# A change to a kernel

A Trainium2 kernel in Tile for eight cores. Each change is traced through the code before it is run; then its result is given, and at the end why.

## The inputs

From the reference program:

~~~python
D_MODEL = 1024
BATCH = 1
SEQ = 512
DEPTH = 1
N_META = 16
BLOCK = 128
N_PAD = BLOCK - N_META
EPS = 1e-6
N_BRANCH = 4
SB_DIM = 64
SB_HEADS = D_MODEL // 128
SB_W = SB_HEADS * SB_DIM
RET_QK = 64
RET_V = 128
RET_HEADS = D_MODEL // 256
RET_QK_W = RET_HEADS * RET_QK
RET_V_W = RET_HEADS * RET_V
RW_DIM = 64
RW_HEADS = D_MODEL // 128
RW_W = RW_HEADS * RW_DIM
RW_W_LORA = 64
RW_A_LORA = 64
RW_V_LORA = 32
RW_G_LORA = 128
RW_IN = 3 * RW_W + RW_W_LORA + RW_A_LORA + RW_G_LORA
RW_LN_EPS = 64e-5
SW_DIM = 64
SW_QH = D_MODEL // 128
SW_KVH = SW_QH // 4
SW_G = SW_QH // SW_KVH
SW_Q_W = SW_QH * SW_DIM
SW_KV_W = SW_KVH * SW_DIM
WINDOW = 128
D_FF = 4 * D_MODEL
IN_SIZES = (SB_W, SB_W, SB_W,
            RET_QK_W, RET_QK_W, RET_V_W, RET_V_W,
            RW_IN,
            SW_Q_W, SW_KV_W, SW_KV_W,
            N_BRANCH * D_MODEL)
N_IN = 3 * SB_W + 2 * RET_QK_W + 2 * RET_V_W + RW_IN + SW_Q_W + 2 * SW_KV_W + N_BRANCH * D_MODEL
~~~

The reference program's inputs, by name, type and shape, before any split over the cores:

~~~text
x: bfloat16 [1, 512, 1024]
meta: bfloat16 [16, 1024]
norm1_g: bfloat16 [1, 1024]
w_in: bfloat16 [1, 1024, 9728]
rw_mu: bfloat16 [1, 1792]
rw_w0: bfloat16 [1, 512]
rw_w2: bfloat16 [1, 64, 512]
rw_a0: bfloat16 [1, 512]
rw_a2: bfloat16 [1, 64, 512]
rw_g2: bfloat16 [1, 128, 512]
rw_kk: bfloat16 [1, 512]
rw_ka: bfloat16 [1, 512]
rw_rk: bfloat16 [1, 8, 64]
rw_ln_g: bfloat16 [1, 512]
rw_ln_b: bfloat16 [1, 512]
rw_v0: bfloat16 [0, 512]
rw_v1: bfloat16 [0, 1024, 32]
rw_v2: bfloat16 [0, 32, 512]
sw_qn_g: bfloat16 [1, 64]
sw_kn_g: bfloat16 [1, 64]
sw_sink: bfloat16 [1, 8]
p_sb: bfloat16 [1, 512, 1024]
p_ret: bfloat16 [1, 512, 1024]
p_rw: bfloat16 [1, 512, 1024]
p_sw: bfloat16 [1, 512, 1024]
w_o: bfloat16 [1, 1024, 1024]
norm2_g: bfloat16 [1, 1024]
w_up: bfloat16 [1, 1024, 4096]
w_down: bfloat16 [1, 4096, 1024]
~~~

## The kernel

This version passes the check below. Parts that the changes do not touch are left out, as marked.

~~~python
from contextlib import contextmanager
import numpy as np
import ml_dtypes
import concourse.bass as bass
import concourse.tile as tile
from concourse import mybir
BF = mybir.dt.bfloat16
F32 = mybir.dt.float32
F16 = mybir.dt.float16
U16 = mybir.dt.uint16
I32 = mybir.dt.int32
A = mybir.AluOpType
AF = mybir.ActivationFunctionType
AX = mybir.AxisListType
ALL8 = ("core_a", "core_b", "hbm")
GROUPS = [list(range(8))]
C0 = -0.5 * float(np.exp(-0.5))
NEG = -1.0e30
def input_shard_spec():
    last = (None, None, ALL8)
    vec = (None, ALL8)
    return {
        "rw_w0": vec, "rw_a0": vec, "rw_kk": vec, "rw_ka": vec, "rw_ln_g": vec, "rw_ln_b": vec,
        "rw_w2": last, "rw_a2": last, "rw_g2": last, "rw_rk": (None, ALL8, None),
        "sw_sink": vec,
        "p_sb": last, "p_ret": last, "p_rw": last, "p_sw": last,
        "w_up": last, "w_down": (None, None, ("core_b", "hbm")),
    }
# ... lines 29 to 67 left out
def build(tc, ins, outs, dbg=None):
# ... lines 69 to 81 left out
    with tc.sbuf_pool(name="sb", bufs=1) as P, tc.psum_pool(name="ps", bufs=1) as PP:
        def sb(shape, dt, name, tag=None, bufs=1):
            return P.tile(shape, dt, name=name, tag=tag or name, bufs=bufs)
        cnt = [0]
        def pair(tag="B"):
            return bank(tag=tag + "0"), bank(tag=tag + "1")
        def bank(dt=F32, tag="bank"):
            cnt[0] += 1
            return PP.tile([128, 512] if dt == F32 else [128, 1024], dt, name=f"pk{cnt[0]}", tag=tag, bufs=2 if tag == "bank" else 1)
        turn = [0]
        def any_bank(dt=F32):
            turn[0] += 1
            return bank(dt, ("bank", "mix", "B0", "B1", "bank", "rwk", "A0", "A1")[turn[0] % 8])
        pinned = [False]
        last = [None]
        def behind(ins, prev):
            tc.add_manual_dep(ins.ins, prev.ins.name, mybir.DependencyInfo(mybir.DependencyClass.NoSync, mybir.DependencyReason.DATA), reason="order")
        def pin(ins):
            if pinned[0]:
                if last[0] is not None:
                    behind(ins, last[0])
                last[0] = ins
            return ins
        def mm(out, lhsT, rhs, start=True, stop=True):
            return pin(nc.tensor.matmul(out, lhsT, rhs, start=start, stop=stop))
        def tp(out, in_, idn):
            return pin(nc.tensor.transpose(out, in_, idn))
        @contextmanager
        def later(n=3000):
            was = pinned[0]
            pinned[0] = False
            with tc.high_priority(offset=-n):
                yield
            pinned[0] = was
        dma = nc.sync.dma_start
        onesb = sb([128, 1], BF, "onesb")
        nc.vector.memset(onesb[:], 1.0)
        warm = sb([128, 1], BF, "warm")
        nc.scalar.activation(warm[:], onesb[:], AF.Tanh)
        wz = sb([128, 512], BF, "wz")
        nc.vector.memset(wz[:], 0.0)
        pwz = bank(tag="mix")
        for i in range(18):
            nc.tensor.matmul(pwz[:], wz[:, 0:128], wz[:], start=True, stop=True)
        X = sb([128, 4, 1024], BF, "X")
        FR = sb([128, 4, 1024], BF, "FR")
        XM = sb([128, 1024], BF, "XM")
        nc.vector.memset(XM[:], 0.0)
        xr = ins["x"][0].rearrange("(b p) d -> p b d", p=128)
        dma(X[:, 0], xr[:, 0])
        dma(XM[112:128, :], ins["meta"][:, :])
        G1B = sb([128, 8], BF, "G1B")
        nc.scalar.dma_start(G1B[:], ins["norm1_g"][0].rearrange("(k p) -> p k", p=128))
        dma(X[:, 1], xr[:, 1])
        CB = sb([128, 640], BF, "CB")
        ident = CB[:, 0:128]
        mask4 = CB[:, 128:640]
        nc.scalar.dma_start(ident, d_cb[:, 0:128])
        dma(X[:, 2], xr[:, 2])
        dma(X[:, 3], xr[:, 3])
        wi = ins["w_in"][0].rearrange("(k p) n -> p k n", p=128)
        WZ = sb([128, 8, 640], BF, "WZ")
        WT = sb([128, 8, 512], BF, "WT")
        WG = sb([128, 8, 4, 128], BF, "WG")
        WV2 = sb([128, 8, 64], BF, "WV2")
        def wseg(dst, off):
            dma(dst, wi[:, :, bass.ds(off, dst.shape[-1])])
        PV = sb([128, 16], BF, "PV")
        PL = sb([128, 16], BF, "PL")
        PF = sb([128, 16], F32, "PF")
        nc.vector.memset(PV[:], 0.0)
        nc.vector.memset(PL[:], 0.0)
        mu = ins["rw_mu"][0]
        def pcol(q, t, c, lo, hi, src):
            q(t[lo:hi, c:c + 1], src.unsqueeze(1))
        sd = nc.scalar.dma_start
        gp = nc.gpsimd.dma_start
        W2X = sb([65, 64], BF, "W2X")
        A2X = sb([128, 64], BF, "A2X")
        pcol(gp, PV, 1, 0, 128, mu[1536:1664])
        pcol(gp, PV, 4, 0, 64, ins["rw_a0"][0])
        pcol(gp, PV, 5, 0, 64, ins["rw_kk"][0])
        pcol(gp, PV, 6, 0, 64, ins["rw_ka"][0])
        sd(W2X[0:64, :], ins["rw_w2"][0])
        sd(W2X[64:65, :], ins["rw_w0"][:, :])
        sd(A2X[64:128, :], ins["rw_a2"][0])
        dma(WZ[:, :, 128:384], wi[:, :, 4608:4864])
        pcol(dma, PV, 0, 0, 64, mu[bass.ds(pid * 64, 64)])
        pcol(dma, PV, 0, 64, 128, mu[bass.ds(pid * 64 + 512, 64)])
        wseg(WZ[:, :, 0:64], pid * 64 + 3072)
        wseg(WZ[:, :, 64:128], pid * 64 + 3584)
        TM = sb([128, 2, 129], F32, "TM")
        dma(TM[:], d_tm[:, :].rearrange("p (a t) -> p a t", a=2))
        CSX = sb([65, 2, 129], BF, "CSX")
        dma(CSX[64:65], d_cs[:, :].rearrange("p (a t) -> p a t", a=2))
        dma(mask4, d_cb[:, 128:640])
        wseg(WT[:, :, 448:512], pid * 64 + 4096)
        BR = sb([128, 4, 64], BF, "BR")
        dma(BR[:, 0], mu[bass.ds(pid * 64 + 1024, 64)].partition_broadcast(128))
        CM = sb([128, 7, 2, 64], U16, "CM")
        dma(CM[:], d_cm[:, :].rearrange("p (l a t) -> p l a t", l=7, a=2))
        wseg(WZ[:, :, 512:576], pid * 64)
        wseg(WZ[:, :, 576:640], pid * 64 + 512)
        wseg(WZ[:, :, 384:448], (pid // 2) * 64 + 1536)
        wseg(WZ[:, :, 448:512], (pid // 2) * 64 + 1792)
        DEC = sb([128, 528], F32, "DEC")
        for q in range(2):
            dma(DEC[64 * q:64 * q + 64, :], d_dec[bass.ds(pid, 1), q, :][0].partition_broadcast(64))
        wseg(WT[:, :, 0:64], pid * 64 + 1024)
        wseg(WT[:, :, 64:128], (pid // 4) * 64 + 5504)
        wseg(WT[:, :, 128:192], pid * 64 + 2048)
        wseg(WT[:, :, 192:256], (pid // 4) * 64 + 5376)
        wseg(WT[:, :, 256:320], pid * 64 + 4864)
        wseg(WT[:, :, 320:384], pid * 64 + 2560)
        RM = sb([128, 8], F32, "RM")
        dma(RM[:], d_rm[bass.ds(pid, 1), :][0].partition_broadcast(128))
        SWB = sb([128, 288], F32, "SWB")
        IDF = sb([128, 128], F16, "IDF")
        dma(IDF[:], d_id[:, :])
        dma(SWB[:], d_bias[bass.ds(pid, 1), :, :][0])
        for b in range(4):
            wseg(WG[:, :, b], pid * 128 + 5632 + 1024 * b)
        PW = sb([128, 2, 8, 128], BF, "PW")
        for p0, j0, n in ((0, 0, "p_sb"), (64, 0, "p_ret"), (64, 1, "p_rw"), (0, 1, "p_sw")):
            dma(PW[p0:p0 + 64, j0], ins[n][0].rearrange("(r p) n -> p r n", p=64))
        XO = sb([64, 1024], BF, "XO")
        dma(XO[:], ins["x"][0, bass.ds(pid * 64, 64), :])
        WU = sb([128, 8, 512], BF, "WU")
        dma(WU[:], ins["w_up"][0].rearrange("(k p) n -> p k n", p=128))
        WD = sb([128, 32, 256], BF, "WD")
        PM = sb([128, 8], F32, "PM")
        mh = sb([128, 16], F32, "mh")
        nc.gpsimd.memset(mh[:], -0.5)
        hT = sb([128, 8, 641], BF, "hT")
        nc.gpsimd.memset(hT[:, :, 0:113], 0.0)
        th = sb([65, 640], BF, "th")
        nc.gpsimd.memset(th[:], 0.0)
        nc.gpsimd.memset(th[64:65, :], 1.0)
        ssx = sb([128, 5], F32, "ssx")
        junk = FR[:, 3]
        rsx = sb([128, 5], F32, "rsx")
        pinned[0] = True
        hc = {}
        pza = zt_ps = None
        hi_ = {}
        def h_stat(c):
            src = XM[:] if c == 0 else X[:, c - 1]
            nc.scalar.activation(junk, src, AF.Square, accum_out=ssx[:, c:c + 1])
            v = nc.gpsimd.tensor_scalar(out=ssx[:, c:c + 1], in0=ssx[:, c:c + 1], scalar1=1.0 / 1024, scalar2=1e-6, op0=A.mult, op1=A.add)
            if c:
                behind(v, pw_[0])
            pw_[0] = nc.gpsimd.tensor_tensor(out=rsx[:, c:c + 1], in0=ssx[:, c:c + 1], in1=mh[:, 0:1], op=A.pow)
            return pw_[0]
        pw_ = [None]
        dve = [None]
        def in_turn(ins):
            if dve[0] is not None:
                behind(ins, dve[0])
            dve[0] = ins
            return ins
        DG = {}
        def h_diag(c):
            D = DG[c] = sb([128, 128], BF, f"diag{c}", f"swt{c}" if c < 4 else "rkp")
            hi_[c] = in_turn(nc.vector.tensor_scalar(out=D[:], in0=ident, scalar1=rsx[:, c:c + 1], scalar2=None, op0=A.mult))
        def h_block(c):
            H = XM[:] if c == 0 else X[:, c - 1]
            D = DG[c]
            n, lo = (16, 112) if c == 0 else (128, 0)
            for q in range(1 if c == 0 else 2):
                ks = range(8) if c == 0 else range(4 * q, 4 * q + 4)
                pt = bank(tag=("bank", "bank")[q] if c % 2 else ("mix", "rwk")[q])
                for i, k in enumerate(ks):
                    mm(pt[:, i * n:i * n + n], H[:, k * 128:(k + 1) * 128], D[:, lo:128])
                t0 = 1 + 128 * c + lo
                if EV[c][q]:
                    for i, k in enumerate(ks):
                        nc.scalar.activation(hT[:, k, t0:t0 + n], pt[:, i * n:i * n + n], AF.Identity, scale=G1[:, k:k + 1])
                else:
                    pv = pt[:, 0:n * len(ks)].rearrange("p (k t) -> p k t", t=n)
                    in_turn(nc.vector.tensor_tensor(out=hT[:, ks[0]:ks[-1] + 1, t0:t0 + n], in0=pv, in1=G1[:, ks[0]:ks[-1] + 1].unsqueeze(2).to_broadcast([128, len(ks), n]), op=A.mult))
        EV = ((0,), (0, 0), (0, 1), (0, 1), (0, 1))
        SEQ = "d0 d1 h0 d2 h1 d3 h2 w0 d4 h3 w1 h4 w2 r0 r1 w3 r2 w4 r3 r4".split()
        G1 = sb([128, 8], F32, "G1")
        nc.gpsimd.tensor_copy(G1[:], G1B[:])
        def z_block(ps, col, c):
            main, meta = ps
            o = meta[:, 0:16] if c == 0 else main[:, 128 * c - 128:128 * c]
            lo, hi = (113, 129) if c == 0 else (128 * c + 1, 128 * c + 129)
            for k in range(8):
                mm(o, WZ[:, k, col:col + 128], hT[:, k, lo:hi], start=(k == 0), stop=(k == 7))
        pwa = pair("A")
        prk = pair("B")
        h_stat(0)
        for step in SEQ:
            c = int(step[1])
            if step[0] == "d":
                if c < 4:
                    lastpow = h_stat(c + 1)
                h_diag(c)
            elif step[0] == "h":
                h_block(c)
            elif step[0] == "w":
                z_block(pwa, 128, c)
            else:
                z_block(prk, 0, c)
        lasth = hi_[4]
        with tc.issue_after(lastpow.ins):
            pcol(gp, PL, 0, 0, 128, mu[1664:1792])
            pcol(gp, PL, 1, 0, 64, ins["rw_rk"][0, 0])
            gp(BR[:, 1], ins["rw_ln_g"][0].partition_broadcast(128))
            gp(BR[:, 2], ins["rw_ln_b"][0].partition_broadcast(128))
            pcol(gp, PL, 2, 0, 64, ins["sw_qn_g"][0])
            pcol(gp, PL, 3, 0, 64, ins["sw_kn_g"][0])
            gp(BR[:, 3, 0:1], ins["sw_sink"][0].partition_broadcast(128))
            G2 = sb([128, 64], BF, "G2")
            gp(G2[:], ins["rw_g2"][0])
            N2 = sb([128, 8], BF, "N2")
            gp(N2[:], ins["norm2_g"][0].rearrange("(k p) -> p k", p=128))
            onesf = sb([128, 528], F32, "onesf")
            nc.gpsimd.memset(onesf[:], 1.0)
            KR = sb([64, 5, 2, 128], BF, "KR")
            BK = sb([64, 5, 2, 128], BF, "BK")
            sqk = sb([64, 640], BF, "sqk")
            rkp = sb([64, 640], BF, "rkp")
            for tt in (KR, BK):
                nc.gpsimd.memset(tt[:, 0, :, 0:112], 0.0)
            nc.gpsimd.memset(sqk[:, 0:112], 0.0)
            nc.gpsimd.memset(rkp[:, 0:112], 0.0)
            T = sb([128, 5, 128], BF, "T")
            TT = sb([128, 5, 128], BF, "TT")
            XS = sb([128, 5, 128], BF, "XS")
            nc.gpsimd.memset(XS[:], 0.0)
            for tt in (T, TT):
                nc.gpsimd.tensor_copy(tt[:], ident.unsqueeze(1).to_broadcast([128, 5, 128]))
        def shift_mix(ps, m, m1, out):
            main, meta = ps
            t = sb([128, 528], F32, f"smt{cnt[0]}", "smt", 2)
            nc.scalar.activation(t[:, 0:16], meta[:, 0:16], AF.Identity, scale=m1)
            nc.scalar.activation(t[:, 16:528], main[:], AF.Identity, scale=m1)
            nc.vector.tensor_copy(out[:, 0:1], t[:, 0:1])
            nc.vector.scalar_tensor_tensor(out=out[:, 1:17], in0=meta[:, 0:16], scalar=m, in1=t[:, 1:17], op0=A.mult, op1=A.add)
            nc.vector.scalar_tensor_tensor(out=out[:, 17:528], in0=main[:, 0:511], scalar=m, in1=t[:, 17:528], op0=A.mult, op1=A.add)
        with tc.issue_after(lasth.ins):
            nc.vector.tensor_copy(PF[:], PV[:])
            nc.vector.tensor_scalar(out=PM[:, 0:3], in0=PF[:, 0:3], scalar1=-1.0, scalar2=1.0, op0=A.mult, op1=A.add)
            nc.vector.tensor_scalar(out=PM[:, 3:5], in0=PF[:, 3:5], scalar1=0.5, scalar2=None, op0=A.mult)
            nc.vector.tensor_scalar(out=PM[:, 5:6], in0=PF[:, 6:7], scalar1=0.5, scalar2=None, op0=A.mult)
            nc.vector.tensor_scalar(out=PM[:, 6:7], in0=PF[:, 6:7], scalar1=-0.5, scalar2=1.0, op0=A.mult, op1=A.add)
            wv2f = sb([128, 64], BF, "wv2f")
            WV1 = sb([128, 8, 64], BF, "WV1")
            nc.vector.tensor_scalar(out=wv2f[:], in0=BR[:, 0], scalar1=-1.0, scalar2=1.0, op0=A.mult, op1=A.add)
            nc.vector.tensor_tensor(out=WV2[:], in0=WT[:, :, 448:512], in1=BR[:, 0].unsqueeze(1).to_broadcast([128, 8, 64]), op=A.mult)
            nc.vector.tensor_tensor(out=WV1[:], in0=WT[:, :, 448:512], in1=wv2f[:].unsqueeze(1).to_broadcast([128, 8, 64]), op=A.mult)
        VR = sb([128, 5, 64], BF, "VR")
        V4 = sb([128, 5, 192], BF, "V4")
        QK = sb([128, 5, 128], F32, "QK")
        QH = sb([128, 5, 128], F16, "QH")
        sbg = sb([128, 4, 64], BF, "sbg")
        tbg = sb([128, 4, 64], F32, "tbg")
        GT = sb([128, 4, 512], BF, "GT")
        YT = sb([128, 2, 512], BF, "YT")
        YP = ((0, 0), (64, 0), (64, 1), (0, 1))
        flipped = {}
        def flip(src, bidx, tag="mix"):
            pt = bank(BF, tag)
            for i in range(4):
                flipped[bidx] = tp(pt[0:64, i * 128:i * 128 + 128], src[:, i], ident)
            p0, j0 = YP[bidx]
            nc.scalar.copy(YT[p0:p0 + 64, j0], pt[0:64, 0:512])
        def rv():
            pv_ = bank()
            for c in range(5):
                for k in range(8):
                    mm(pv_[:, c * 64:c * 64 + 64], hT[:, k, 1 + c * 128:129 + c * 128], WV1[:, k], start=(k == 0), stop=False)
                    if k % 4 == 3:
                        yield
                for k in range(8):
                    mm(pv_[:, c * 64:c * 64 + 64], hT[:, k, c * 128:128 + c * 128], WV2[:, k], start=False, stop=(k == 7))
                    if k % 4 == 3:
                        yield
            nc.scalar.copy(VR[:], pv_[:, 0:320].rearrange("p (c e) -> p c e", c=5))
        def zt(ps, col):
            main, meta = ps
            for k in range(8):
                mm(meta[:, 0:16], WZ[:, k, col:col + 128], hT[:, k, 113:129], start=(k == 0), stop=(k == 7))
            yield
            for k in range(8):
                mm(main[:], WZ[:, k, col:col + 128], hT[:, k, 129:641], start=(k == 0), stop=(k == 7))
                yield
        def tok(c):
            pw = bank()
            n = 384 if c else 256
            for k in range(8):
                mm(pw[:, 0:n], hT[:, k, 1 + c * 128:129 + c * 128], WT[:, k, 0:n], start=(k == 0), stop=(k == 7))
                yield
            m = 128 if c else 64
            nc.scalar.copy(V4[:, c], pw[:, 0:192])
            nc.scalar.copy(QK[:, c, 0:m], pw[:, 192:192 + m])
            if c > 0:
                nc.scalar.activation(tbg[:, c - 1], pw[:, 320:384], AF.Tanh, scale=0.5)
                nc.vector.scalar_tensor_tensor(out=sbg[:, c - 1], in0=tbg[:, c - 1], scalar=1.0, in1=pw[:, 320:384], op0=A.add, op1=A.mult)
        def gate(b):
            pz = bank()
            for k in range(8):
                o = mm(pz[:], WG[:, k, b], hT[:, k, 129:641], start=(k == 0), stop=(k == 7))
                if b == 3 and k in (0, GK):
                    behind(o, flipped[1 if k == 0 else 3])
                yield
            nc.scalar.activation(GT[:, b], pz[:], AF.Tanh, scale=0.5)
        def gather(cc, q, dst, src, pat="R p f -> S p R f"):
            r = cc.sems[q]
            cc.wait_inc(r, cc.remote_dma_broadcast_einops(dst, src, remote_sem=r, repeat=pat), acquire=[dst])
        def a2a(cc, q, dst, src):
            r = cc.sems[q]
            cc.wait_inc(r, cc.remote_dma_broadcast_einops(dst, src, remote_sem=r, rearrange="R p S f -> S p R f"), acquire=[dst])
        cgd = sb([128, 64], BF, "cgd")
        sgm = sb([128, 64], BF, "sgm")
        SG = sb([128, 8, 64], BF, "SG")
        PLF = sb([128, 4], F32, "PLF")
        lg = sb([128, 4, 64], F32, "lg")
        qb = sb([128, 4, 64], F32, "qb")
        zg = sb([128, 65], BF, "zg")
        def rw_gate():
            ps = bank()
            for k in range(8):
                mm(ps[:, 0:65], WZ[:, k, 256:384], hT[:, k, bass.ds(pidt * 64 + 128, 65)], start=(k == 0), stop=(k == 7))
            yield
            nc.scalar.copy(zg[:], ps[:, 0:65])
            with later(LB):
                behind(nc.vector.tensor_copy(PLF[:, 0:1], PL[:, 0:1]), mark[0])
                behind(nc.vector.tensor_scalar(out=PLF[:, 1:2], in0=PL[:, 0:1], scalar1=-1.0, scalar2=1.0, op0=A.mult, op1=A.add), mark[0])
                nc.vector.tensor_scalar(out=cgd[:], in0=zg[:, 1:65], scalar1=PLF[:, 1:2], scalar2=None, op0=A.mult)
                nc.vector.scalar_tensor_tensor(out=cgd[:], in0=zg[:, 0:64], scalar=PLF[:, 0:1], in1=cgd[:], op0=A.mult, op1=A.add)
                nc.scalar.activation(cgd[:], cgd[:], AF.Tanh, scale=0.5)
                nc.gpsimd.tensor_scalar(out=sgm[:], in0=cgd[:], scalar1=0.5, scalar2=0.5, op0=A.mult, op1=A.add)
                with tc.collective(replica_groups=GROUPS, shared_outs=[SG[:]], sems=1) as cc:
                    gather(cc, 0, SG[:], sgm[:])
# ... lines 419 to 433 left out
        SBT = sb([128, 2, 1281], F32, "SBT")
        Am = [sb([128, 640], BF, f"sba{i}") for i in range(4)]
        AT = [sb([128, 640], BF, f"sbt{i}") for i in range(2)]
        def sb_a(i):
            n = 128 * (i + 1)
            m = min(512, 16 + n)
            w, s, a = SBT[:, i % 2, 0:640], SBT[:, i % 2, 640:1281], Am[i]
            nc.gpsimd.memset(a[:, 0:112], 0.0)
            ps = bank(tag="B0")
            q_ = qT[:, 128 + 128 * i:256 + 128 * i]
            mm(ps[:, 0:m], q_, kT[:, 112:112 + m])
            nc.scalar.activation(w[:, 112:112 + m], ps[:, 0:m], AF.Tanh, scale=0.0625)
            if i == 3:
                pm = bank(tag="mix")
                mm(pm[:, 0:16], q_, kT[:, 624:640])
                nc.scalar.activation(w[:, 624:640], pm[:, 0:16], AF.Tanh, scale=0.0625)
            nc.gpsimd.affine_select(out=w[:, n:128 + n], in_=w[:, n:128 + n], pattern=[[-1, 128]], compare_op=A.is_gt, fill=-1.0, base=0, channel_multiplier=1)
            nc.gpsimd.tensor_scalar(out=w[:, 112:128 + n], in0=w[:, 112:128 + n], scalar1=-0.5, scalar2=0.5, op0=A.mult, op1=A.add)
            nc.gpsimd.memset(s[:, 128 + n:129 + n], 1.0)
            hi, init = 128 + n, 1.0
            for lo in ((112 + n) // 2, 112) if i > 1 else (112,):
                nc.vector.tensor_tensor_scan(out=s[:, hi - 1:lo - 1:-1], data0=w[:, hi - 1:lo - 1:-1], data1=onesf[:, 0:hi - lo], initial=init, op0=A.mult, op1=A.mult)
                hi, init = lo, s[:, lo:lo + 1]
            nc.gpsimd.tensor_tensor(out=a[:, 112:128 + n], in0=s[:, 113:129 + n], in1=s[:, 112:128 + n], op=A.subtract)
        def sb_b(i):
            n = 128 * (i + 1)
            a, at = Am[i], AT[i % 2]
            pt = bank(BF, "mix")
            for j in range(i + 2):
                tp(pt[:, j * 128:j * 128 + 128], a[:, j * 128:j * 128 + 128], ident)
            nc.scalar.copy(at[:, 0:128 + n], pt[:, 0:128 + n])
            po = bank(tag="mix")
            for j in range(i + 2):
                mm(po[0:64, 0:128], V4[:, j, 0:64], at[:, j * 128:j * 128 + 128], start=(j == 0), stop=(j == i + 1))
            nc.scalar.copy(YT[0:64, 0, i * 128:i * 128 + 128], po[0:64, 0:128])
        rqk = sb([128, 528], BF, "rqk")
        rkk = sb([64, 528], BF, "rkk")
        RP = sb([128, 5, 512], BF, "RP")
        kpad = sb([64, 128], BF, "kpad")
        ssr = sb([128, 4], F32, "ssr")
        ssr2 = sb([128, 4], F32, "ssr2")
        nwi = sb([128, 4], I32, "nwi")
        nwt = sb([128, 4], F32, "nwt")
        ret_done = [None]
        jk2 = sb([128, 64], BF, "jk2")
        YRE = sb([128, 4, 64], BF, "YRE")
        def ret_a():
            nc.gpsimd.memset(RP[:, 0], 0.0)
            nc.gpsimd.memset(kpad[:], 0.0)
            nc.gpsimd.tensor_copy(kpad[:, 112:128], rkk[:, 0:16])
            for c in range(5):
                q0 = max(c - 1, 0) * 128
                pp_ = bank(tag="B0")
                lhs = kpad[:] if c == 0 else rkk[:, 16 + (c - 1) * 128:16 + c * 128]
                mm(pp_[:, q0:512], lhs, rqk[0:64, 16 + q0:528])
                if c == 0:
                    nc.scalar.copy(RP[:, 0], pp_[:])
                else:
                    nc.vector.tensor_tensor(out=RP[:, c, q0:q0 + 128], in0=pp_[:, q0:q0 + 128], in1=mask4[:, 128:256], op=A.mult)
                    if c < 4:
                        nc.scalar.copy(RP[:, c, q0 + 128:512], pp_[:, q0 + 128:512])
        SSG = sb([128, 8, 4], F32, "SSG")
        SSM = sb([128, 4, 8], F32, "SSM")
        def ret_b():
            pro = bank(tag="B0")
            for i in range(4):
                for c in range(i + 2):
                    mm(pro[:, i * 64:i * 64 + 64], RP[:, c, i * 128:i * 128 + 128], V4[:, c, 128:192], start=(c == 0), stop=(c == i + 1))
            for i in range(4):
                nc.scalar.activation(jk2[:], pro[:, i * 64:i * 64 + 64], AF.Square, accum_out=ssr[:, i:i + 1])
            with tc.collective(replica_groups=GROUPS, shared_outs=[SSG[:]], sems=1) as cc:
                gather(cc, 0, SSG[:], ssr[:])
            return pro
        def ret_c(pro):
            nc.vector.tensor_tensor(out=SSM[:], in0=SSG[:].rearrange("p r i -> p i r"), in1=RM[:].unsqueeze(1).to_broadcast([128, 4, 8]), op=A.mult)
            nc.vector.tensor_reduce(out=ssr2[:], in_=SSM[:], axis=AX.X, op=A.add)
            nc.vector.tensor_scalar(out=ssr2[:], in0=ssr2[:], scalar1=4.0 / 128, scalar2=4e-6, op0=A.mult, op1=A.add)
            nc.vector.tensor_scalar(out=nwi[:], in0=ssr2[:].bitcast(I32), scalar1=1, scalar2=None, op0=A.logical_shift_right)
            nc.vector.tensor_scalar(out=nwi[:], in0=nwi[:], scalar1=-1.0, scalar2=float(0x5F3759DF), op0=A.mult, op1=A.add)
            y = nwi[:].bitcast(F32)
            for _ in range(3):
                nc.vector.tensor_tensor(out=nwt[:], in0=y, in1=y, op=A.mult)
                nc.vector.scalar_tensor_tensor(out=nwt[:], in0=nwt[:], scalar=-0.5, in1=ssr2[:], op0=A.mult, op1=A.mult)
                nc.vector.scalar_tensor_tensor(out=y, in0=nwt[:], scalar=1.5, in1=y, op0=A.add, op1=A.mult)
            for i in range(4):
                ret_done[0] = nc.vector.scalar_tensor_tensor(out=YRE[:, i], in0=pro[:, i * 64:i * 64 + 64], scalar=y[:, i:i + 1], in1=sbg[:, i], op0=A.mult, op1=A.mult)
            flip(YRE, 1, "B0")
        ssq = sb([128, 10], F32, "ssq")
        rqk10 = sb([128, 10], F32, "rqk10")
        gqk = sb([64, 1], F32, "gqk")
        jk3 = sb([128, 64], BF, "jk3")
        sq_ = sb([64, 640], F16, "swq")
        sk_ = sb([64, 640], F16, "swk")
        sm = sb([128, 4, 4], F32, "sm")
        sink32 = sb([128, 1], F32, "sink32")
        L = [sb([128, 288], F32, f"swl{i}") for i in range(4)]
        PN = [sb([128, 288], BF, f"swp{i}") for i in range(4)]
        PT = [sb([128, 384], BF, f"swt{i}") for i in range(4)]
        YSW = sb([128, 4, 64], BF, "YSW")
        ptq = [None]
        def sw_prep(c):
            if c == 0:
                nc.scalar.copy(VM[:], V4[96:128, 0, 64:128])
                nc.gpsimd.tensor_copy(sink32[:], BR[:, 3, 0:1])
                nc.gpsimd.tensor_copy(SWB0[:], SWB[:])
                nc.gpsimd.memset(SWB0[:, 128:256], NEG)
                nc.gpsimd.tensor_tensor(out=gqk[:], in0=PL[0:64, 2:3], in1=PL[0:64, 3:4], op=A.mult)
            na = 2 if c else 1
            cc_ = slice(2 * c, 2 * c + na)
            for a_ in range(na):
                nc.scalar.activation(jk3[:], QK[:, c, 64 * a_:64 * a_ + 64], AF.Square, accum_out=ssq[:, 2 * c + a_:2 * c + a_ + 1])
            nc.gpsimd.tensor_scalar(out=ssq[:, cc_], in0=ssq[:, cc_], scalar1=1.0 / 64, scalar2=1e-6, op0=A.mult, op1=A.add)
            nc.gpsimd.tensor_tensor(out=rqk10[:, cc_], in0=ssq[:, cc_], in1=mh[:, 0:na], op=A.pow)
            w = 64 * na
            nc.gpsimd.tensor_tensor(out=QH[:, c, 0:w].rearrange("p (a e) -> p a e", a=na), in0=QK[:, c, 0:w].rearrange("p (a e) -> p a e", a=na), in1=rqk10[:, cc_].unsqueeze(2).to_broadcast([128, na, 64]), op=A.mult)
            if c == 0:
                ptq[0] = bank(F16, "B1")
            cs = slice(128 * c, 128 * c + 128)
            pt = ptq[0][:, cs]
            tp(pt[0:w], QH[:, c, 0:w], IDF[:])
            nc.vector.tensor_scalar(out=sk_[:, cs], in0=pt[0:64], scalar1=gqk[:], scalar2=0.125, op0=A.mult, op1=A.mult)
            if c:
                nc.scalar.copy(sq_[:, cs], pt[64:128])
        VM = sb([32, 64], BF, "VM")
        SWB0 = sb([128, 288], F32, "SWB0")
        def sw_blocks(i):
            yield 0, 128, slice(128 * (i + 1), 128 * (i + 2)), V4[:, i + 1, 64:128]
            if i:
                yield 128, 128, slice(128 * i, 128 * (i + 1)), V4[:, i, 64:128]
            yield 256, 32, slice(96, 128), VM[:]
        def sw_logits(i):
            ps = bank(tag="A" + str(i % 2))
            l = L[i]
            for o, w, ks, v_ in sw_blocks(max(i, 1)):
                ks = slice(ks.start - 128, ks.stop - 128) if i == 0 and o < 256 else ks
                mm(ps[:, o:o + w], sq_[:, 128 * (i + 1):128 * (i + 2)], sk_[:, ks])
            nc.vector.tensor_tensor_reduce(out=l[:], in0=ps[:, 0:288], in1=(SWB if i else SWB0)[:], scale=1.0, scalar=sink32[:], op0=A.add, op1=A.max, accum_out=sm[:, 0, i:i + 1])
            nc.vector.tensor_scalar(out=sm[:, 1, i:i + 1], in0=sm[:, 0, i:i + 1], scalar1=-1.0, scalar2=None, op0=A.mult)
            nc.scalar.activation(PN[i][:], l[:], AF.Exp, bias=sm[:, 1, i:i + 1], accum_out=sm[:, 2, i:i + 1])
        def sw_out():
            nc.scalar.activation(sm[:, 3], sm[:, 1], AF.Exp, bias=sink32[:])
            pso = bank(tag="B1")
            for i in range(4):
                pt = bank(BF, ("rwk", "A0", "rwk", "A1")[i])
                for o, w, ks, v_ in sw_blocks(i):
                    tp(pt[0:w, o:o + 128], PN[i][:, o:o + w], ident)
                p_ = PT[i]
                n = 256 if i else 128
                nc.scalar.copy(p_[:, 0:n], pt[:, 0:n])
                nc.scalar.copy(p_[0:32, 256:384], pt[0:32, 256:384])
                for o, w, ks, v_ in sw_blocks(i):
                    mm(pso[:, i * 64:i * 64 + 64], p_[0:w, o:o + 128], v_, start=(o == 0), stop=(w == 32))
            first = nc.vector.tensor_tensor(out=sm[:, 2], in0=sm[:, 2], in1=sm[:, 3], op=A.add)
            if ret_done[0] is not None:
                behind(first, ret_done[0])
            nc.vector.reciprocal(sm[:, 2], sm[:, 2])
            mark[0] = nc.vector.tensor_tensor(out=YSW[:], in0=pso[:, 0:256].rearrange("p (c e) -> p c e", c=4), in1=sm[:, 2].unsqueeze(2).to_broadcast([128, 4, 64]), op=A.mult)
            flip(YSW, 3, "A0")
        def filler():
            yield from rv()
            ps = bank(), bank(tag="B1")
            yield from zt(ps, 512)
            nc.scalar.copy(kT[:, 112:128], ps[1][64:128, 0:16])
            nc.scalar.copy(qT[:, 128:640], ps[0][0:64, :])
            nc.scalar.copy(kT[:, 128:640], ps[0][64:128, :])
            yield from rw_gate()
            ps = bank(), bank(tag="B1")
            yield from zt(ps, 384)
            with later(200):
                nc.vector.tensor_tensor(out=rqk[:, 0:16], in0=ps[1][:, 0:16], in1=DEC[:, 0:16], op=A.mult)
                nc.vector.tensor_tensor(out=rqk[:, 16:528], in0=ps[0][:], in1=DEC[:, 16:528], op=A.mult)
                nc.vector.tensor_copy(rkk[:], rqk[64:128, :])
            with later(300):
                ret_a()
            for c in range(5):
                yield from tok(c)
                if c == 0:
                    with later(LB):
                        for i in range(4):
                            sb_a(i)
                with later(LB if c < LC else 0):
                    sw_prep(c)
                    if c > 0:
                        sb_b(c - 1)
            for b in (2, 0, 1, 3)[:1]:
                yield from gate(b)
        LB = 1000
        LC = 4
        F = filler()
        FI = ((3, 4),) * 4 + ((2, 2),) * 3
        GK = 4
        mark = [lasth]
        def fill(n):
            for _ in range(n):
                next(F, None)
        cwa = sb([128, 528], BF, "cwa")
        shift_mix(pwa, PF[:, 1:2], PM[:, 1:2], cwa)
        nc.scalar.activation(th[0:64, 112:640], cwa[0:64, :], AF.Tanh)
        fill(12)
        pw0 = bank(tag="rwk")
        for c in range(5):
            mm(pw0[:, c * 64:c * 64 + 64], th[:, c * 128:c * 128 + 128], W2X[:])
        ts1 = sb([128, 5, 64], F32, "ts1")
        tsf = ts1[:].rearrange("p c e -> p (c e)")
        nc.scalar.activation(tsf, pw0[:, 0:320], AF.Tanh, scale=0.5)
        crk = sb([128, 528], BF, "crk")
        shift_mix(prk, PF[:, 0:1], PM[:, 0:1], crk)
        ck = sb([64, 528], BF, "ck")
        ckk = sb([64, 528], BF, "ckk")
        cr = crk[0:64, :]
        nc.vector.tensor_copy(ck[:], crk[64:128, :])
        nc.vector.tensor_scalar(out=ckk[:], in0=ck[:], scalar1=PF[0:64, 5:6], scalar2=None, op0=A.mult)
        ta = sb([64, 528], BF, "ta")
        ps, pm = pair()
        mm(pm[0:64, 0:16], A2X[64:128, :], cwa[64:128, 0:16])
        mm(ps[0:64, :], A2X[64:128, :], cwa[64:128, 16:528])
        nc.scalar.activation(ta[:, 0:16], pm[0:64, 0:16], AF.Tanh, bias=PM[0:64, 4:5], scale=0.5)
        nc.scalar.activation(ta[:, 16:528], ps[0:64, :], AF.Tanh, bias=PM[0:64, 4:5], scale=0.5)
        fill(4)
        E = sb([64, 6, 129], BF, "E")
        Ei = sb([64, 6, 129], BF, "Ei")
        pD = pair("A")
        for c in range(5):
            o = pD[c // 3][0:64, (c % 3) * 129:(c % 3) * 129 + 129]
            mm(o, th[64:65, 0:64], CSX[64:65, min(c, 1)], start=True, stop=False)
            mm(o, ts1[:, c], TM[:, min(c, 1)], start=False, stop=True)
        for g, n in ((0, 3), (1, 2)):
            for ee, sc in ((E, C0), (Ei, -C0)):
                nc.scalar.activation(ee[:, 3 * g:3 * g + n].rearrange("p c t -> p (c t)"), pD[g][0:64, 0:n * 129], AF.Exp, scale=sc)
        Fc = sb([64, 4], F32, "Fc")
        kka = sb([64, 528], BF, "kka")
        mk = sb([64, 528], BF, "mk")
        kp = sb([64, 528], BF, "kp")
        nc.gpsimd.tensor_tensor(out=sqk[:, 112:640], in0=ckk[:], in1=ckk[:], op=A.mult)
        nc.vector.tensor_scalar(out=mk[:], in0=ta[:], scalar1=PM[0:64, 5:6], scalar2=PM[0:64, 6:7], op0=A.mult, op1=A.add)
        nc.vector.tensor_tensor(out=kp[:], in0=ck[:], in1=mk[:], op=A.mult)
        nc.vector.scalar_tensor_tensor(out=kka[:], in0=ta[:], scalar=1.0, in1=ckk[:], op0=A.add, op1=A.mult)
        fill(8)
        pn = bank(tag="rwk")
        for c in range(5):
            mm(pn[:, c:c + 1], sqk[:, c * 128:(c + 1) * 128], onesb[0:64, :])
        n2 = sb([128, 5], F32, "n2")
        nc.vector.tensor_scalar(out=n2[:], in0=pn[:, 0:5], scalar1=1e-24, scalar2=2.0, op0=A.max, op1=A.mult)
        nc.vector.reciprocal(n2[:], n2[:])
        def segs(dst, src, j, e, sh):
            yield dst[:, 0, j, 112:128], src[:, 0:16], e[:, 0, 112 + sh:128 + sh]
            for c in (1, 3):
                yield dst[:, c:c + 2, j, :], src[:, c * 128 - 112:c * 128 + 144].rearrange("p (c t) -> p c t", c=2), e[:, c:c + 2, sh:128 + sh]
        plan = [list(segs(KR, ckk, 0, E, 0)), list(segs(BK, kka, 0, Ei, 1)), list(segs(KR, cr, 1, E, 1)), list(segs(BK, kp, 1, Ei, 1))]
        for gi in (1, 0, 2):
            for pl in plan:
                o, a, e = pl[gi]
                mark[0] = nc.vector.tensor_tensor(out=o, in0=a, in1=e, op=A.mult)
        fill(3)
        QS = sb([128, 5, 512], BF, "QS")
        QR = sb([128, 5, 256], BF, "QR")
        for c, tag in ((1, "A0"), (2, "A1"), (0, "rwk"), (3, "A0"), (4, "A1")):
            pq = bank(tag=tag)
            fill(1)
            rhs = KR[:, c].rearrange("p a t -> p (a t)")
            mm(pq[:, 0:256], BK[:, c, 0], rhs)
            mm(pq[:, 256:512], BK[:, c, 1], rhs)
            nc.vector.scalar_tensor_tensor(out=QS[:, c, 0:256], in0=pq[:, 0:256], scalar=n2[:, c:c + 1], in1=mask4[:, 0:256], op0=A.mult, op1=A.mult)
            nc.scalar.copy(QR[:, c], pq[:, 256:512])
            with later(300):
                nc.gpsimd.tensor_tensor(out=QS[:, c, 256:512], in0=QR[:, c], in1=mask4[:, 256:512], op=A.mult)
        nc.vector.tensor_tensor(out=Fc[:].unsqueeze(2), in0=E[:, 0:4, 128:129], in1=Ei[:, 1:5, 0:1], op=A.mult)
        KT = sb([128, 5, 64], BF, "KTk")
        BT = sb([128, 5, 64], BF, "BTk")
        RH = sb([128, 5, 128], BF, "RH")
        def key_rows():
            ptk = bank(BF)
            for c in range(5):
                tp(ptk[:, c * 192:c * 192 + 64], KR[:, c, 0], ident[0:64, 0:64])
                tp(ptk[:, c * 192 + 64:c * 192 + 128], BK[:, c, 1], ident[0:64, 0:64])
                tp(ptk[:, c * 192 + 128:c * 192 + 192], BK[:, c, 0], ident[0:64, 0:64])
            pv3 = ptk[:, 0:960].rearrange("p (c j e) -> p c j e", c=5, j=3)
            nc.scalar.copy(RH[:, :, 0:64], pv3[:, :, 0])
            nc.scalar.copy(KT[:], pv3[:, :, 1])
            nc.vector.tensor_tensor(out=BT[:], in0=pv3[:, :, 2], in1=n2[:].unsqueeze(2).to_broadcast([128, 5, 64]), op=A.mult)
        def value_rows():
            pbv = bank()
            for c in range(5):
                mm(pbv[:, c * 64:c * 64 + 64], QS[:, c, 256:384], VR[:, c])
            nc.scalar.copy(RH[:, :, 64:128], pbv[:, 0:320].rearrange("p (c e) -> p c e", c=5))
        pinv = pair("A")
        pit = bank(tag="rwk")
        for lv in range(7):
            b = 1 << lv
            def half(ap, hi):
                return ap.rearrange("p c (n two b) -> p c n two b", two=2, b=b)[:, :, :, hi]
            def cols(ap):
                return ap.rearrange("p (c n b) -> p c n b", n=64 // b, b=b)
            if lv == 0:
                for gi, cs in enumerate(((0, 1, 2), (3, 4))):
                    n = len(cs)
                    c0, c1 = cs[0], cs[-1] + 1
                    px = pinv[gi][:, 0:64 * n]
                    mk_ = [CM[:, lv, k].rearrange("p (n b) -> p n b", b=b).unsqueeze(1).to_broadcast([128, n, 64, 1]) for k in range(2)]
                    for i, c in enumerate(cs):
                        mm(px[:, i * 64:i * 64 + 64], QS[:, c, 0:128], half(T[:, c0:c1], 0)[:, i])
                    nc.vector.copy_predicated(half(TT[:, c0:c1], 1), mk_[1], half(QS[:, c0:c1, 0:128], 1))
                    mark[0] = nc.vector.copy_predicated(half(T[:, c0:c1], 0), mk_[0], cols(px))
                fill(FI[lv][1])
                continue
            g_ = []
            for gi, cs in enumerate(((0, 1, 2) if lv < 4 else (1, 2), (3, 4))):
                n = len(cs)
                c0, c1 = cs[0], cs[-1] + 1
                px = pinv[gi][:, 0:64 * n]
                pyt = pit[:, 192 * gi:192 * gi + 64 * n]
                th_, tth, xsh = half(T[:, c0:c1], 0), half(TT[:, c0:c1], 1), half(XS[:, c0:c1], 0)
                g_.append((cs, px, pyt, th_, tth, xsh))
                for i, c in enumerate(cs):
                    mm(px[:, i * 64:i * 64 + 64], QS[:, c, 0:128], th_[:, i])
                nc.scalar.copy(xsh, cols(px))
            fill(FI[lv][0])
            if lv == 1:
                key_rows()
            if lv == 4:
                value_rows()
            for cs, px, pyt, th_, tth, xsh in g_:
                for i, c in enumerate(cs):
                    mm(px[:, i * 64:i * 64 + 64], TT[:, c], xsh[:, i])
                for i, c in enumerate(cs):
                    mm(pyt[:, i * 64:i * 64 + 64], XS[:, c], tth[:, i])
            for k in range(2):
                for cs, px, pyt, th_, tth, xsh in g_:
                    mk_ = CM[:, lv, k].rearrange("p (n b) -> p n b", b=b).unsqueeze(1).to_broadcast([128, len(cs), 64 // b, b])
                    mark[0] = nc.vector.copy_predicated((th_, tth)[k], mk_, cols((px, pyt)[k]))
            fill(FI[lv][1])
        UN = sb([128, 5, 128], BF, "UN")
# ... lines 766 to 771 left out
        RTP = sb([64, 4, 128], BF, "RTP")
        PHT = sb([64, 3, 64], BF, "PHT")
        GS = sb([64, 4, 64], BF, "GS")
# ... lines 775 to 780 left out
        def state(c):
            o = bank(tag="A1" if c % 2 == 0 else "rwk")[0:64, 0:64]
            if c > 0:
                mm(o, PHT[:, c - 1], GS[:, c - 1], start=True, stop=False)
            mm(o, KT[:, c], VR[:, c], start=(c == 0), stop=False)
            mm(o, BT[:, c], UN[:, c, 64:128], start=False, stop=True)
            nc.vector.tensor_scalar(out=GS[:, c], in0=o, scalar1=Fc[:, c:c + 1], scalar2=None, op0=A.mult)
# ... lines 788 to 796 left out
        YRW = sb([128, 4, 64], BF, "YRW")
# ... lines 798 to 800 left out
        py = bank(tag="rwk")
# ... lines 802 to 834 left out
        YG = [sb([128, 8, 512], BF, "YG0", "X"), sb([128, 8, 512], BF, "YG1", "WT")]
# ... lines 836 to 858 left out
        WO = [sb([128, 4, 1024], BF, f"WO{i}", t) for i, t in enumerate(("FR", "WZ"))]
# ... lines 860 to 863 left out
        def keep_warm(n):
            pz = any_bank()
            for i in range(n):
                mm(pz[:], wz[:, 0:128], wz[:])
        keep_warm(8)
        MG = sb([128, 8, 64], BF, "MG")
        XX = sb([128, 4, 8, 2, 64], BF, "XX", "SBT")
        with tc.collective(replica_groups=GROUPS, shared_outs=[MG[:], XX[:]], sems=5) as cc:
# ... lines 872 to 876 left out
            XTO = sb([128, 512], BF, "XTO", "T")
# ... lines 878 to 882 left out
            for q in range(4):
                po_ = any_bank()
                for m in range(2):
                    for k in range(8):
                        d0 = (q * 2 + m) * 128
                        mm(po_[:, m * 64:m * 64 + 64], WO[k // 4][:, k % 4, d0:d0 + 128], MG[:, k], start=(k == 0), stop=(k == 7))
                hs = slice(q * 128, q * 128 + 128)
                nc.vector.scalar_tensor_tensor(out=X2T[:, hs], in0=po_[:, 0:128], scalar=0.5, in1=XTO[:, hs], op0=A.mult, op1=A.add)
                gather(cc, 1 + q, XX[:, q].rearrange("p r m t -> p r (m t)"), X2T[:, hs])
        U = [sb([128, 2, 8, 256], BF, f"U{j}", t) for j, t in enumerate(("WG", "hT"))]
        rl = sb([128, 2, 512], BF, "rl", "QS")
        UG = [sb([128, 2, 8, 256], BF, f"UG{j}", t) for j, t in enumerate(("X", "WT"))]
        OGt = sb([128, 4, 8, 128], BF, "OGt", "WZ")
        OS = sb([128, 512], BF, "OS", "XS")
        with tc.collective(replica_groups=GROUPS, shared_outs=[g[:] for g in UG] + [OGt[:]], sems=8) as cc:
            keep_warm(1)
            def up(pu, f, q, m):
                k = 2 * q + m
                mm(pu[:], WU[:, k, f * 128:f * 128 + 128], XX[:, q, :, m], start=(k == 0), stop=(k == 7))
# ... lines 902 to 912 left out
            SQX = sb([128, 4, 2, 512], BF, "SQX", "FR")
# ... lines 914 to 919 left out
            XW = sb([128, 512], BF, "XW")
            for j in range(2):
                dma(XW[:, 256 * j:256 * j + 256].rearrange("p (a r b t) -> p a r b t", a=1, r=4, b=1), XX[:, bass.ds(pid % 4, 1), bass.ds((pid // 4) * 4, 4), j:j + 1, :])
            r2 = sb([128, 2], F32, "r2")
            x2t = sb([128, 2, 256], F32, "x2t", "RP")
            def norms():
                pss = any_bank()
                for i in range(2):
                    for k in range(8):
                        mm(pss[:, i:i + 1], SQX[:, k // 2, k % 2, bass.ds((pidt // 4) * 256 + i * 128, 128)], onesb[:], start=(k == 0), stop=(k == 7))
                nc.vector.tensor_scalar(out=r2[:], in0=pss[:, 0:2], scalar1=1.0 / 1024, scalar2=1e-6, op0=A.mult, op1=A.add)
                nc.vector.reciprocal(r2[:], r2[:])
                ptx = any_bank(BF)
                for i in range(2):
                    for j in range(2):
                        tp(ptx[:, i * 256 + j * 128:i * 256 + j * 128 + 128], XW[:, j * 256 + i * 128:j * 256 + i * 128 + 128], ident)
                nc.scalar.copy(x2t[:].rearrange("p i f -> p (i f)"), ptx[:, 0:512])
            def down(pd, i, c, f):
                for r in range(8):
                    mm(pd[:, 0:128], UG[f // 2][:, f % 2, r, i * 128:i * 128 + 128], WD[:, 4 * r + f, c * 128:c * 128 + 128], start=(f == 0 and r == 0), stop=(f == 3 and r == 7))
            for i in range(2):
# ... lines 941 to 948 left out
                for c in range(2):
# ... lines 950 to 952 left out
                    os_ = OS[:, i * 256 + c0:i * 256 + c0 + 128]
                    nc.vector.scalar_tensor_tensor(out=os_, in0=pds[c][:, 0:128], scalar=r2[:, i:i + 1], in1=x2t[:, i, c0:c0 + 128], op0=A.mult, op1=A.add)
                    gather(cc, 4 + 2 * i + c, og[:, :, c], os_)
                for h in range(2):
# ... lines 957 to 961 left out
def kernel(tc, ins, outs):
    build(tc, ins, outs)
~~~

## The check

Each version is built for the chip and then run in the instruction-level simulator with its race detector on. The run must end, and the outputs must be finite and agree with the reference within bounds. A version can fail by a data race, a semaphore race, a deadlock, NaN or inf, wrong values, a read of memory that it has not written, or a refusal by the build. The simulator fills memory that was never written with NaN and refuses most reads of bytes that still belong to an earlier tile. Tile gives a tile its slot at its first write; tiles of one tag take their slots in the order in which the code first writes them, while other ready work may be reordered; a deadlock over slots is found when the kernel is built.

## Change 1, to the kernel above

~~~diff
--- before.py
+++ after.py
@@ -260,7 +260,7 @@
                     pv = pt[:, 0:n * len(ks)].rearrange("p (k t) -> p k t", t=n)
                     in_turn(nc.vector.tensor_tensor(out=hT[:, ks[0]:ks[-1] + 1, t0:t0 + n], in0=pv, in1=G1[:, ks[0]:ks[-1] + 1].unsqueeze(2).to_broadcast([128, len(ks), n]), op=A.mult))
         EV = ((0,), (0, 0), (0, 1), (0, 1), (0, 1))
-        SEQ = "d0 d1 h0 d2 h1 d3 h2 w0 d4 h3 w1 h4 w2 r0 r1 w3 r2 w4 r3 r4".split()
+        SEQ = "d0 d1 h0 d2 h1 d3 h2 w0 r0 d4 w1 h3 w2 h4 r1 w3 r2 w4 r3 r4".split()
         G1 = sb([128, 8], F32, "G1")
         nc.gpsimd.tensor_copy(G1[:], G1B[:])
         def z_block(ps, col, c):
@@ -607,7 +607,7 @@
                 ret_a()
             for c in range(5):
                 yield from tok(c)
-                if c == 0:
+                if c == 1:
                     with later(LB):
                         for i in range(4):
                             sb_a(i)
~~~

### Trace

1. What the diff alters.
   - Hunk 1 changes only the string `SEQ`. `r0` moves from after `w2` to right after `w0`. `d4` now follows `r0`, `w1` precedes `h3`, and `w2` precedes `h4`. It touches `diag4` (tag `rkp`), `hT` columns, the transient banks `bank`, `mix`, `rwk`, and the pairs `pwa` (A0, A1) and `prk` (B0, B1).
   - Hunk 2 delays the four `sb_a(i)` calls in `filler` from after `tok(0)` to after `tok(1)`. It touches `SBT`, `Am`, tags `B0` and `mix`, and `qT`, `kT`, `onesf`.

2. Is any step lost or doubled? New list: d0 d1 h0 d2 h1 d3 h2 w0 r0 d4 w1 h3 w2 h4 r1 w3 r2 w4 r3 r4. That is five each of d, h, w and r, so 20 as before.

3. Does a z step read `hT` columns before their writer?
   - `h_block(0)` writes from `t0 = 1 + 0 + 112 = 113`, 16 wide, and `z_block(…, 0)` reads 113:129. Both w0 and r0 follow h0.
   - `h_block(2)` writes 257:385, and w2 reads `128*2+1` = 257 to 385. It now follows h2, h3 and precedes h4, and h4 writes only 513:641.
   - w1 reads 129:257 after h1. r1, w3, r2, w4, r3 and r4 all follow their blocks.
   The columns are written first in each case.

4. Does each h follow its d, and does the manual chain turn back? h3 uses `DG[3]` and h4 uses `DG[4]`, set by d3 and d4, both earlier. `in_turn` orders VectorE as d0, d1, h0, d2, h1, d3, h2, d4, h3, h4; w and r add nothing to it, so this chain equals the old one. `h_stat(4)` is still made at d3, so `lastpow` exists, and `lasth = hi_[4]` is still the d4 instruction.

5. Can r0 in the pinned PE chain block something it waits for? It needs `WZ[:, :, 0:128]` from two sync-queue DMAs traced far earlier. Those write a fresh buffer and wait on no matmul, so r0 can stall but not close a loop. d4 needs `rsx[:, 4:5]` from GpSimd and `ident`, neither of which waits on r0. The `rkp` memset waits for h4's reads of `diag4`, and h4 needs only d4 and earlier work; `lastpow` lies ahead of the memset.

6. PSUM groups. r0 first writes `meta` of `prk` (B1), a tag with no earlier tile. r1 starts in `main` (B0). w1, w2, w3, w4 fill A0 at columns 0, 128, 256, 384, each a full group of eight with `start=(k == 0)`. The Trainium skill's PSUM page says a `first_mm` clears the bits of the whole bank but not the data; no group is left half-summed when another starts, so completed sums survive. Transient tiles keep the order h0, h1, h2, h3, h4 per tag: h3 reuses `bank` after h1's evacuation, and h4 reuses `mix` and `rwk` after h2's. None of those evacuations depends on a moved z step.

7. When does `sb_a` land now? Filler yields: rv 20, zt 9 (29), rw_gate 1 in the printed part (30), zt 9 (39), tok(0) 40–47, tok(1) 48–55. Main calls 12+4+8+3+5 = 32; lv0 36; lv1 39, 43; lv2 46, 50; lv3 53, 57. The old call ran on the 48th `next`, in lv2; the new one on the 56th, in lv3. `sb_a` itself yields nothing, so totals do not shift.

8. Does the delay reorder a slot tag? Between those points main allocates no `B0` or `mix`; `pinv` and `pit` already hold A0, A1, rwk. tok(1) takes `bank`, and `sw_prep(0)` takes `ptq` on B1. So B0 still goes ret_a five times, then sb_a four times; `mix` still goes `pm` of sb_a(3), then sb_b. The `ptq` tile stays open in B1, but sb_a never asks for B1.

9. Does a consumer run ahead of `Am`? `sb_b(c - 1)` first runs at c=1, i.e. `sb_b(0)` reading `Am[0][:, 0:256]`. In that trip `if c == 1:` precedes it, and sb_a(0) writes 0:112 by memset and 112:256 by the subtract. At c=4, sb_b(3) reads 0:640, all written. `V4[:, 0]` and `V4[:, 1]` come from tok(0) and tok(1). The inputs `qT`, `kT` were copied before rw_gate, and `onesf` earlier still. `SBT` halves alternate by `i % 2` as before, with tracked reuse.

10. Left-out lines: the callers of ret_b and the remaining fills are unseen, but the yield count they consume is unchanged, and the guarded `sb_a` loop of the c=1 trip runs in the printed lv3.

11. Weighing: no fault found. The riskiest access is `sb_b(0)` reading `Am[0]` in the same trip, closed by the `if c == 1:` block standing before it; next is r0's early place in the PE chain, closed by DMAs that wait on nothing from PE. The forecast is a pass.

Verdict before the run: it passes the check (chance of passing: 94 in 100).

### Result

The version passed the check.

## Why change 1 passed

A near version produced NaN or inf:

~~~text
concourse.bass_interp.WorkerFailure: Worker process crashed during simulation: 1 (exit code 1), 2 (exit code 1), 3 (exit code 1), 4 (exit code 1), 5 (exit code 1), 6 (exit code 1), 7 (exit code 1), 8 (exit code 1)
Worker 1 raised bass_rust.NonfiniteError: pk45_931 has 32768 nan elements, 100%
(The other workers' errors are in this exception's `raised`, and on stderr.)
~~~

From that version to this one:

~~~diff
--- before.py
+++ after.py
@@ -261,5 +261,5 @@
                     in_turn(nc.vector.tensor_tensor(out=hT[:, ks[0]:ks[-1] + 1, t0:t0 + n], in0=pv, in1=G1[:, ks[0]:ks[-1] + 1].unsqueeze(2).to_broadcast([128, len(ks), n]), op=A.mult))
         EV = ((0,), (0, 0), (0, 1), (0, 1), (0, 1))
-        SEQ = "d0 d1 h0 d2 h1 d3 h2 w0 d4 h3 w1 h4 w2 r0 r1 w3 r2 w4 r3 r4".split()
+        SEQ = "d0 d1 h0 d2 h1 d3 h2 w0 r0 d4 w1 h3 w2 h4 r1 w3 r2 w4 r3 r4".split()
         G1 = sb([128, 8], F32, "G1")
         nc.gpsimd.tensor_copy(G1[:], G1B[:])
@@ -608,5 +608,5 @@
             for c in range(5):
                 yield from tok(c)
-                if c == 2:
+                if c == 1:
                     with later(LB):
                         for i in range(4):
~~~

The moved `sb_a` calls could most easily have broken the read in `sb_b(0)`. Within `filler`, each trip runs `tok(c)`, then the guarded `sb_a` loop, then `sw_prep(c)` and, for `c > 0`, `sb_b(c - 1)`. The first consumer is therefore `sb_b(0)` at c=1. It transposes `a[:, 0:256]` of `Am[0]`. With `if c == 1:` the loop stands earlier in that same trip, so `sb_a(0)` has issued its memset of 0:112 and its subtract into 112:256. The deciding rule is Tile's: it tracks accesses in the order the code makes them, so a read made before the write gets unwritten memory.

The near version shows this. With `if c == 2:` the trip c=1 calls `sb_b(0)` while no `Am` tile has been written. The message reports 32768 nan elements, 100%. That is 128 x 256, the size of `pt[:, 0:128 + n]` for i=0, so the tile is likely the `pt` of `sb_b(0)`.

The other hunk differs too, but the near version's `SEQ` is that of the first kernel, which passes, so it did not make the NaN. The new `SEQ` is sound as well: `w1` reads columns after `h1`, `w2` after `h2`, `w3` after `h3`, and `r0` after `h0`.

On a chip. No chip run of this version is shown, and a pass in the simulator leaves that open.

The trace in hindsight. The forecast was right. Step 9 decided it: `sb_b(0)` reads `Am[0][:, 0:256]` in the trip where the guard stands before it. The recount of step 7 agrees: 32 calls in main before the levels, then 36, 39, 43, 46, 50, 53, 57, with the loop reached on the 56th `next` instead of the 48th. That count relies on the one printed yield of the partly left-out `rw_gate`, and step 10 says the callers of `ret_b` are unseen. The pass settles, for the simulator, the doubt about `r0` standing early in the PE chain and about the slot order of `B0` and `mix`.

To carry over. When a producer call inside a generator is moved to a later loop trip, find the first trip whose consumer takes the index one behind, here `sb_b(c - 1)` at c=1, and check that the producer is still called before it.
